# A change to a kernel

A Trainium2 kernel in raw Bass. Each change is traced through the code before it is run; then its result is given, and at the end why.

## The inputs

From the reference program:

~~~python
D_MODEL = 1024
BATCH = 1
SEQ = 1024
DEPTH = 2
DEC_BATCH = 8
DEC_SEQ = 4
PAST_LEN = 256
PAGE_SIZE = 128
N_A_LAYERS = DEPTH // 2
N_B_LAYERS = DEPTH - N_A_LAYERS
D_RNN = D_MODEL
N_LRU_BLOCKS = 8
LRU_BLOCK = D_RNN // N_LRU_BLOCKS
LRU_C = 8.0
CONV_A_WIDTH = 4
N_HEADS = 16
HEAD_DIM = D_MODEL // N_HEADS
D_FF = 3 * D_MODEL
CONV_F_WIDTH = 3
Q_BLOCK = 128
FORGET_BIAS_OFFSET = 3.0
RMS_EPS = 1e-6
kernel_name = "yoco_hawk_fox_convffn_step"
~~~

The reference program's inputs, by name, type and shape:

~~~text
x_prompt: float32 [1, 1024, 1024]
x_sample: float32 [8, 4, 1024]
cache_k: float32 [20, 128, 16, 64]
cache_v: float32 [20, 128, 16, 64]
cache_logf: float32 [20, 128, 16]
state_lru_h: float32 [1, 8, 1024]
state_lru_conv: float32 [1, 8, 3, 1024]
state_ffn_conv: float32 [2, 8, 2, 3072]
page_table: int32 [8, 2]
norm_a_g: float32 [1, 1024]
w_a_in: float32 [1, 1024, 2048]
conv_a_w: float32 [1, 4, 1024]
conv_a_b: float32 [1, 1024]
w_a_gate: float32 [1, 8, 128, 256]
b_a_gate: float32 [1, 8, 256]
lru_lambda: float32 [1, 1024]
w_a_out: float32 [1, 1024, 1024]
norm_f_g: float32 [2, 1024]
w_f_in: float32 [2, 1024, 6144]
conv_f_w: float32 [2, 3, 3072]
conv_f_b: float32 [2, 3072]
w_f_out: float32 [2, 3072, 1024]
norm_kv_g: float32 [1024]
w_kv: float32 [1024, 2064]
b_forget: float32 [16]
norm_b_g: float32 [1, 1024]
w_q: float32 [1, 1024, 1024]
w_o: float32 [1, 1024, 1024]
norm_out_g: float32 [1024]
~~~

## The kernel

This version passes the check below. Parts that the changes do not touch are left out, as marked.

~~~python
from contextlib import ExitStack
import numpy as np
import concourse.bass as bass
from concourse import mybir
F32 = mybir.dt.float32
F32R = mybir.dt.float32r
BF16 = mybir.dt.bfloat16
I32 = mybir.dt.int32
ALU = mybir.AluOpType
ACT = mybir.ActivationFunctionType
P = 128
D = 1024
KT = D // P
SEQ = 1024
DB, DS = 8, 4
NS = DB * DS
T = SEQ + NS
CH = T // 3
TAIL = SEQ - 2 * CH
NH, HD = 16, 64
NHP = NH // 2
PAST, PAGE = 256, 128
NPG = PAST // PAGE
# ... lines 24 to 27 left out
NQB = SEQ // P
# ... lines 29 to 31 left out
SCALE = HD ** -0.5
DK = PAST + NS
YCHUNKS = [(0, 384), (384, 768), (768, 1056)]
B_CONSTS = 6 + DB * NPG
UNITS = 1 + 2 * NQB
J_AOUT, J_F0 = 2 * KT, 3 * KT
def rec_job(n):
    return max(2 * n - 1, 0)
def branch_job(n):
    return min(2 * n + 2, J_AOUT - 1)
J_FG = J_F0 + FSTEPS * FJ
J_QKV = J_FG + 1
# ... lines 44 to 54 stand in the diff
        base = (nc.sbuf_base + 31) // 32 * 32
        end = [base]
        def at(name, shape, dt, offset):
            return nc.alloc_sbuf_tensor_at(name, shape, dt, offset=offset)
        def region(floats):
# ... lines 60 to 63 left out
        def sem(name):
            return ctx.enter_context(nc.semaphore(name))
        o_x7 = end[0] + 4 * (KT - 1) * T
        X = at("X", [P, KT, T], F32, region(KT * T))
        o_x = region(2 * KT * T)
        end_x = o_x + 8 * KT * T
        XH = at("XH", [P, KT, T], F32R, o_x)
        XL = at("XL", [P, KT, T], F32R, o_x + 4 * KT * T)
        o_y = region(2 * KT * T)
# ... lines 73 to 78 left out
        RS = at("RS", [P, T], F32, region(T))
# ... lines 80 to 86 left out
        rcol = at("rcol", [P, 16], F32, region(16))
# ... lines 88 to 100 left out
        XCH = at("XCH", [P, T], F32R, o); o += 4 * T
# ... lines 102 to 106 left out
        SQ = [GR[:, 0, :], GR[:, 1, :], GI[:, 0, :], GI[:, 1, :], TM[:, 0, :], TM[:, 1, :], U[:, 0, :], U[:, 1, :]]
# ... lines 108 to 126 left out
        fos = at("fos", [P, FT, DB, WF - 1], F32, o_s + 4 * 136)
        o = o_y
        QS = at("QS", [P, T], F32, o); o += 4 * T
        KS = at("KS", [P, T], F32, o); o += 4 * T
        QHL, KHH, KLL = [], [], []
        for h in range(2):
            QHL.append(at(f"QHL{h}", [P, SEQ], F32R, o)); o += 4 * SEQ
            KHH.append(at(f"KHH{h}", [P, SEQ], F32R, o)); o += 4 * SEQ
# ... lines 135 to 146 stand in the diff
        DFc = at("DFc", [P, DK], F32, o); o += 4 * DK
        SEL = at("SEL", [P, 2 * NS], F32, o); o += 8 * NS
        QD = at("QD", [P, DB, 2, DS], F32, o); o += 8 * NS
        assert o <= end_y
        CC = at("CC", [P, DB, PAST], F32, o_u)
        QXd = at("QXd", [P, DB, DB * 2 * DS + 2 * DS], F32, o_c)
        QX = QXd[:, :, :].rearrange("p a b -> p (a b)")[:, 0:2 * NS * DB].rearrange("p (b c) -> p b c", b=DB)
        DM = at("DM", [2 * NS, DK], F32, o_c + 4 * 576)
        VN = at("VN", [NS, P], F32, o_p + 8 * SEQ)
        PTD = at("PTD", [P, 3 * 2 * NS], F32, o_p + 8 * SEQ + 4 * P)
# ... lines 157 to 164 left out
        nmax = at("nmax", [P, UNITS], F32, o_t)
        lsum = at("lsum", [P, UNITS], F32, o_t + 4 * 32)
        linv = at("linv", [P, UNITS], F32, o_t + 4 * 64)
        bfg = at("bfg", [NH, 1], F32, o_t + 4 * 96)
        identB = at("identB", [P, P], BF16, o_t + 4 * 128)
        maskB = at("maskB", [P, P], BF16, o_t + 4 * 192)
        psum = ctx.enter_context(nc.psum_tensor("psum", [P, 8, 512], F32))
        def acc(slot):
# ... lines 173 to 180 stand in the diff
        w_gained, w_hi, w_ready = sem("w_gained"), sem("w_hi"), sem("w_ready")
        job_done, acc_read = sem("job_done"), sem("acc_read")
        x_hi, x_lo, sq_done, sq_sum = sem("x_hi"), sem("x_lo"), sem("sq_done"), sem("sq_sum")
        ms_done, sqrt_done, rstd_ready = sem("ms_done"), sem("sqrt_done"), sem("rstd_ready")
        gw_hi, gw_lo, lam_step = sem("gw_hi"), sem("gw_lo"), sem("lam_step")
        a_pad, a_win, a_rows, a_conv = sem("a_pad"), sem("a_win"), sem("a_rows"), sem("a_conv")
        xc_done, xc_hi, xc_lo = sem("xc_done"), sem("xc_hi"), sem("xc_lo")
        gate_mm, gate_rd = sem("gate_mm"), sem("gate_rd")
# ... lines 189 to 198 left out
        h_done, h_hi, h_lo, f_out = sem("h_done"), sem("h_hi"), sem("h_lo"), sem("f_out")
        b_const, fg_one, fg_step, fg_act = sem("b_const"), sem("fg_one"), sem("fg_step"), sem("fg_act")
        lf_ready, lf_out, nf_out = sem("lf_ready"), sem("lf_out"), sem("nf_out")
        lnt, lnx, df_mm, df_rd, qx_zero = sem("lnt"), sem("lnx"), sem("df_mm"), sem("df_rd"), sem("qx_zero")
        nf_ld, sel_ld, mask_ready = sem("nf_ld"), sem("sel_ld"), sem("mask_ready")
        logits_seen, probs_seen = sem("logits_seen"), sem("probs_seen")
        cc_ld = [sem(f"cc_ld{b}") for b in range(DB)]
        q_hi, q_lo, k_hi, k_lo, qd_done = sem("q_hi"), sem("q_lo"), sem("k_hi"), sem("k_lo"), sem("qd_done")
# ... lines 207 to 213 stand in the diff
        y_mm, y_evicted, y_squared, y_summed = sem("y_mm"), sem("y_evicted"), sem("y_squared"), sem("y_summed")
        y_col, y_root, y_rcol, y_rs = sem("y_col"), sem("y_root"), sem("y_rcol"), sem("y_rs")
        def wait(eng, s, v):
            if not isinstance(v, int) or v > 0:
                eng.wait_ge(s, v)
        def wait_apart(eng, s, v, seen):
            eng.wait_ge(s, v)
            if not isinstance(v, int):
                eng.sem_inc(seen, 1)
# ... lines 223 to 231 left out
        def load_weights(sp, src, first, per=0, step=0):
# ... lines 233 to 236 left out
        def hi_weights(act, first, per=0, step=0):
            first, per, step = fixed(first, per, step)
            if first >= J_END:
                return
            J, par, (n, gained) = first + per * step, first % 2, shape_of(first)
            if gained:
                act.wait_ge(w_gained, J - J_FG + 1)
            else:
                act.wait_ge(raw_ld[par], 16 * (first // 2 + 1 + per // 2 * step))
            wait(act, job_done, J - 1)
            nc.scalar.activation(WH[:, par, 0:n], WR[:, par, 0:n], ACT.Copy).then_inc(w_hi, 1)
        def lo_weights(dve, first, per=0, step=0):
            first, per, step = fixed(first, per, step)
            if first >= J_END:
                return
            J, par, (n, _) = first + per * step, first % 2, shape_of(first)
            dve.wait_ge(w_hi, J + 1)
            nc.vector.tensor_tensor(WL[:, par, 0:n], WR[:, par, 0:n], WH[:, par, 0:n].bitcast(F32),
                                    ALU.subtract).then_inc(w_ready, 1)
# ... lines 256 to 338 left out
        def scaled(dve, slot, out):
            return nc.vector.tensor_tensor(thirds(out), acc(slot), thirds(RS[:, :]), ALU.mult)
        block = ctx.enter_context(nc.Block())
        @block.sync
        def _(sp):
# ... lines 344 to 426 left out
            def pair(c, t):
                hp, u0, last = c + 2 * t, UNITS * c + 2 * UNITS * t, c == NHP - 1
                if c == 0:
                    keys_twice(0, 0, 0)
                sp.wait_ge(acc_read, J_QKV + 3 * c + 3 + 6 * t)
                sp.dma_start(outs["v"][hp], VS[:, :]).then_inc(v_out, 16)
                wait(sp, s_read, u0)
                sp.dma_start(NF[:, :], ins["nf"][2 * hp, :].partition_broadcast(P)).then_inc(nf_ld, 16)
                if not last:
                    load_weights(sp, ins["wqkv"][hp + 1, 1], J_QKV + 3 * c + 4, 6, t)
                sp.wait_ge(qk_done, u0 + 1)
                load_cache("cv", hp)
# ... lines 439 to 449 stand in the diff
                    load_weights(sp, ins["wqkv"][hp + 2, 0], J_QKV + 3 * c + 6, 6, t)
                if not last:
                    sp.wait_ge(acc_read, J_QKV + 3 * c + 5 + 6 * t)
                    sp.dma_start(outs["k"][hp + 1], KS[:, :]).then_inc(k_out, 16)
# ... lines 454 to 523 left out
        def _(act):
# ... lines 525 to 544 left out
            nc.scalar.activation(rcol[0:NS, 8:9], psum[0:NS, 6, 8:9], ACT.Sqrt,
                                 bias=cvec[0:NS, 0:1]).then_inc(root_ready, 1)
            act.wait_ge(rs_t, 2)
            nc.scalar.activation(RS[:, 512:SEQ], psum[:, 6, :], ACT.Copy).then_inc(rs_act, 1)
            def conv_hi(n):
                act.wait_ge(xc_done, 2 * (n + 1))
                wait(act, gate_mm, 3 * n)
                nc.scalar.activation(XCH[:, :], XC[:, n % 2, 0:T], ACT.Copy).then_inc(xc_hi, 1)
            def gate_sigmoids(n):
                if n >= 2:
                    act.wait_ge(scan_done, n - 1)
                for c in range(3):
                    act.wait_ge(gate_mm, 3 * n + c + 1)
                    for bank, out, bias in ((6, GR, 5), (7, GI, 6)):
                        nc.scalar.activation(out[:, n % 2, c * CH:(c + 1) * CH], psum[:, bank, 0:CH],
                                             ACT.Sigmoid, bias=apar[:, n, bias:bias + 1]).then_inc(gate_rd, 1)
            def gate_tanh(n):
                act.wait_ge(gate_rd, 6 * (n + 1))
                act.wait_ge(lam_step, 5)
                nc.scalar.activation(TM[:, n % 2, :], GR[:, n % 2, :], ACT.Tanh,
                                     scale=clam[:, n, 1:2]).then_inc(tanh_done, 1)
            def gate_exp(n):
                nc.scalar.activation(GR[:, n % 2, :], GR[:, n % 2, :], ACT.Exp,
                                     scale=clam[:, n, 0:1]).then_inc(a0_done, 1)
            def coefficients(n, weights=None):
                act.wait_ge(mm2_done, n + 1)
                nc.scalar.activation(GR[:, n % 2, :], GR[:, n % 2, :], ACT.Sqrt,
                                     scale=-1.0).then_inc(root_done, 1)
                if weights is not None:
                    hi_weights(act, weights)
                nc.scalar.activation(TM[:, n % 2, 0:SEQ], TM[:, n % 2, 0:SEQ], ACT.Identity,
                                     bias=cvec[:, 1:2], scale=-1.0).then_inc(a_done, 1)
                nc.scalar.activation(aS[:, n, :, 1:], TM[:, n % 2, SEQ:T].rearrange("p (b r) -> p b r", r=DS),
                                     ACT.Identity, bias=cvec[:, 1:2], scale=-1.0).then_inc(a_done, 1)
# ... lines 579 to 584 stand in the diff
                else:
                    act.wait_ge(job_done, J_AOUT)
                act.wait_ge(y_done, 2 * (n + 1))
                nc.scalar.activation(YH[:, n, :], X[:, n, :], ACT.Copy).then_inc(y_hi, 1)
# ... lines 589 to 604 stand in the diff
                y_split_hi(n)
            gate_sigmoids(KT - 1)
            gate_tanh(KT - 1)
            gate_exp(KT - 1)
            for n in range(4, 6):
                y_split_hi(n)
            coefficients(KT - 1)
# ... lines 612 to 666 left out
            def queries_hi(c, t, h):
                act.wait_ge(acc_read, J_QKV + 3 * c + 1 + 6 * t)
                if c > 0:
                    act.wait_ge(qk_done, UNITS * (c - 1) + 1 + (h + 1) * NQB + 2 * UNITS * t)
                nc.scalar.activation(QHL[h][HALF[h], :], QS[HALF[h], 0:SEQ], ACT.Copy).then_inc(q_hi, 1)
            def keys_hi(c, t, h):
                act.wait_ge(acc_read, J_QKV + 3 * c + 2 + 6 * t)
                if c > 0:
                    act.wait_ge(qk_done, UNITS * (c - 1) + 1 + (h + 1) * NQB + 2 * UNITS * t)
# ... lines 676 to 684 stand in the diff
            def pair(c, t):
                hp, u0 = c + 2 * t, UNITS * c + 2 * UNITS * t
                def jq(r):
                    return J_QKV + 3 * c + r, 6, t
# ... lines 689 to 695 stand in the diff
                        keys_hi(c, t, 1)
                    if v == Q_SLOT and c < NHP - 1:
                        queries_hi(c + 1, t, 0)
                    if v == K_SLOT and c < NHP - 1:
                        keys_hi(c + 1, t, 0)
                    if v < UNITS:
                        rows, n = (2 * NS, DK) if v == 0 else (P, P * (UNIT_OF[v][1] + 1))
                        act.wait_ge(s_read, u0 + v + 1)
                        nc.scalar.activation(SB[0:rows, v % 2, 0:n], SB[0:rows, v % 2, 0:n], ACT.Exp,
                                             bias=nmax[0:rows, v:v + 1], scale=-1.0,
                                             accum_out=lsum[0:rows, v:v + 1]).then_inc(e_done, 1)
                    if v == 0:
# ... lines 708 to 745 stand in the diff
                hi_weights(act, J_O + d + 2)
                split_hi(act, 3, d, res_done, d + 1, gain=4)
            root(act, 3)
            ffn_layer(1)
            def y_sqrt(c):
# ... lines 751 to 754 left out
                nc.scalar.activation(rcol[:, col:col + full], bank[:, col:col + full], ACT.Sqrt,
                                     bias=cvec[:, 0:1]).then_inc(y_root, 1)
                if full < 3:
                    nc.scalar.activation(rcol[0:NS, 8:9], bank[0:NS, 8:9], ACT.Sqrt,
                                         bias=cvec[0:NS, 0:1]).then_inc(y_root, 1)
# ... lines 760 to 768 left out
        def _(pe):
            def stream_ready(p):
                return lambda k: pe.wait_ge(x_lo, KT * p + k + 1)
            def gate_chunk(n, c):
# ... lines 773 to 779 left out
                cols = slice(c * CH, (c + 1) * CH)
# ... lines 781 to 863 left out
            def pair(c, t):
                u0, last = UNITS * c + 2 * UNITS * t, c == NHP - 1
                steps = [] if last else [(r, k) for r in range(3) for k in range(KT)]
                def project():
# ... lines 868 to 870 left out
                    first = J_QKV + 3 * (c + 1) + r
                    if k == 0:
                        pe.wait_ge(w_ready, first + 1 + 6 * t)
                        pe.wait_ge(acc_read, first + 6 * t)
                    mm = k_step(k, 0, first % 2, XH, XL, KT)
                    if k == KT - 1:
                        mm.then_inc(job_done, 1)
# ... lines 878 to 884 stand in the diff
                    mm.then_inc(v_t, 1)
                    nc.tensor.transpose(O_ps[0:NS, 0:P], VS[:, SEQ:T], ident[:, :]).then_inc(v_t, 1)
                def logits(v):
                    if v > 0 or c > 0:
                        pe.wait_ge(s_read, u0 + v)
                    if v == 0:
                        pe.wait_ge(df_rd, 1)
                        pe.wait_ge(sel_ld, 16 * (c + 1) + 32 * t)
                        pe.wait_ge(qd_done, 4 * (c + 1) + 8 * t)
                        nc.tensor.matmul(S_ps[0:2 * NS, 0:DK], SEL[:, :], DFc[:, :], start=True, stop=False,
                                         skip_group_check=True)
                        for b in range(DB):
# ... lines 897 to 899 left out
                        nc.tensor.matmul(S_ps[0:2 * NS, PAST:DK], QD[:, :, :, :].rearrange("p b h j -> p (b h j)"),
                                         KS[:, SEQ:T], start=False, stop=True,
                                         skip_group_check=True).then_inc(qk_done, 1)
# ... lines 903 to 910 left out
                    q, n = slice(P * i, P * (i + 1)), P * (i + 1)
                    kll = KLL1_last if last and h == 1 else KLL[h]
                    for a in range(0, n, 512):
                        b = min(a + 512, n)
                        for y, part in ((KHH[h], 0), (kll, 1)):
                            nc.tensor.matmul(S_ps[:, a:b], QHL[h][:, q], y[:, a:b], start=(part == 0),
                                             stop=False, skip_group_check=True)
# ... lines 918 to 968 stand in the diff
                    if v == 0:
# ... lines 970 to 979 stand in the diff
            ffn_layer(1)
            J, par = J_END - 1, (J_END - 1) % 2
            def y_columns(c):
                pe.wait_ge(y_summed, c + 1)
                a, b = YCHUNKS[c]
                tiles = range(a // P, (b + P - 1) // P)
                for i in tiles:
                    m = min(P, b - P * i)
                    mm = nc.tensor.matmul(psum[0:m, 6 + c % 2, i:i + 1], RS[:, P * i:P * i + m], ones[:, 0:1],
                                          start=(i == tiles[0]), stop=(i == tiles[-1]), skip_group_check=True)
                mm.then_inc(y_col, 1)
            def y_spread(c):
                pe.wait_ge(y_rcol, c + 1)
                a, b = YCHUNKS[c]
                for i in range(a // P, (b + P - 1) // P):
                    m = min(P, b - P * i)
                    mm = nc.tensor.transpose(psum[:, 3 * (1 - par) + c, P * i - a:P * i - a + m],
# ... lines 997 to 1000 left out
            for c, (a, b) in enumerate(YCHUNKS):
                for k in range(FT):
                    wh, wl = WH[:, par, k * P:(k + 1) * P], WL[:, par, k * P:(k + 1) * P]
                    for w, h, part in ((wh, FYH, 0), (wh, FYL, 1), (wl, FYH, 2)):
                        mm = nc.tensor.matmul(psum[:, 3 * par + c, 0:b - a], w, h[:, k, a:b],
                                              start=(k == 0 and part == 0), stop=(k == FT - 1 and part == 2),
                                              skip_group_check=True)
# ... lines 1008 to 1017 left out
        def _(dve):
# ... lines 1019 to 1049 left out
            def rec_in(n):
                J, b = rec_job(n), n % 2
                dve.wait_ge(job_done, J + 1)
                if n >= 2:
                    dve.wait_ge(a_rows, 2 * (n - 1))
                scaled_in(dve, J % 2, RB[:, b, :], WA - 1, DS + WA - 1).then_inc(acc_read, 1)
                lo_weights(dve, J + 2)
# ... lines 1057 to 1079 left out
            def conv_lo(n):
                dve.wait_ge(xc_hi, n + 1)
                nc.vector.tensor_tensor(XCL[:, :], XC[:, n % 2, 0:T], XCH[:, :].bitcast(F32),
                                        ALU.subtract).then_inc(xc_lo, 1)
            def complement(n):
                dve.wait_ge(tanh_done, n + 1)
                dve.wait_ge(a0_done, n + 1)
                nc.vector.scalar_tensor_tensor(TM[:, n % 2, :], GR[:, n % 2, :], 1.0, TM[:, n % 2, :],
                                               ALU.add, ALU.mult).then_inc(m_done, 1)
            def minus_square(n):
                dve.wait_ge(m_done, n + 1)
                nc.vector.scalar_tensor_tensor(GR[:, n % 2, :], TM[:, n % 2, :], 2.0, TM[:, n % 2, :],
                                               ALU.subtract, ALU.mult).then_inc(mm2_done, 1)
            def i_times_xc(n):
                dve.wait_ge(gate_rd, 6 * (n + 1))
                nc.vector.tensor_tensor(GI[:, n % 2, :], GI[:, n % 2, :], XC[:, n % 2, 0:T],
                                        ALU.mult).then_inc(ix_done, 1)
            def branch_in(n):
                J = branch_job(n)
                dve.wait_ge(job_done, J + 1)
                scaled(dve, J % 2, U[:, n % 2, :]).then_inc(acc_read, 1)
                lo_weights(dve, J + 2)
            def state(n):
# ... lines 1103 to 1118 left out
            def branch_y(n):
                b = n % 2
                dve.wait_ge(br_gelu, n + 1)
                dve.wait_ge(h_dec, 2 * (n + 1))
                nc.vector.tensor_tensor(X[:, n, 0:SEQ], U[:, b, 0:SEQ], X[:, n, 0:SEQ], ALU.mult).then_inc(y_done, 1)
                nc.vector.tensor_tensor(X[:, n, SEQ:T].rearrange("p (b r) -> p b r", r=DS),
                                        U[:, b, SEQ:T].rearrange("p (b r) -> p b r", r=DS),
                                        bS[:, n, :, 1:], ALU.mult).then_inc(y_done, 1)
            def y_split_lo(n):
                dve.wait_ge(y_hi, n + 1)
                nc.vector.tensor_tensor(YL[:, n, :], X[:, n, :], YH[:, n, :].bitcast(F32),
                                        ALU.subtract).then_inc(y_lo, 1)
            rec_in(0)
            conv(0)
# ... lines 1133 to 1149 stand in the diff
                branch_y(n)
            for n in range(4):
                y_split_lo(n)
            complement(KT - 1)
            minus_square(KT - 1)
            y_split_lo(4)
            y_split_lo(5)
            i_times_xc(KT - 1)
# ... lines 1158 to 1162 left out
            for d in range(KT):
                J = J_AOUT + d
# ... lines 1165 to 1289 left out
            def keys_lo(c, t, h):
# ... lines 1291 to 1293 left out
                if c == NHP - 1 and h == 1:
                    dve.wait_ge(q_lo, 2 * NHP)
                    dve.wait_ge(qd_done, 4 * NHP)
                kll = KLL1_last if c == NHP - 1 and h == 1 else KLL[h]
                nc.vector.tensor_tensor(kll[HALF[h], :], KS[HALF[h], 0:SEQ],
# ... lines 1299 to 1307 stand in the diff
                    decode_queries(0, 0)
                    queries_lo(0, 0, 0)
# ... lines 1310 to 1358 stand in the diff
                dve.wait_ge(o_hi, d + 1)
                nc.vector.tensor_tensor(YL[:, d, :], X[:, d, :], YH[:, d, :].bitcast(F32),
                                        ALU.subtract).then_inc(o_lo, 1)
            for d in range(KT):
                dve.wait_ge(job_done, J_O + d + 1)
                nc.vector.tensor_tensor(thirds(X[:, d, :]), acc((J_O + d) % 2), thirds(XH[:, d, :].bitcast(F32)),
                                        ALU.add).then_inc(acc_read, 1)
                lo_weights(dve, J_O + d + 2)
# ... lines 1367 to 1418 left out
    keys, t = np.arange(PAST), np.arange(PAGE)
# ... lines 1420 to 1447 left out
def kernel(x_prompt, x_sample, cache_k, cache_v, cache_logf, state_lru_h, state_lru_conv, state_ffn_conv,
# ... lines 1449 to 1496 left out
    ins = {n: nc.dram_tensor(f"in_{n}", v.shape, mybir.dt.from_np(v.dtype), kind="ExternalInput").ap()
           for n, v in arrays.items()}
    ins["nf"] = nc.dram_tensor("nf_scratch", (NH, SEQ), F32).ap()
# ... lines 1500 to 1518 left out
~~~

## The check

Each version is built for the chip and then run in the instruction-level simulator with its race detector on. The run must end, and the outputs must be finite and agree with the reference within bounds. A version can fail by a data race, a semaphore race, a deadlock, NaN or inf, wrong values, a read of memory that it has not written, or a refusal by the build. The simulator fills memory that was never written with NaN and refuses most reads of bytes that still belong to an earlier tile.

## Change 1, to the kernel above

~~~diff
--- before.py
+++ after.py
@@ -44,11 +44,12 @@
 J_O = J_QKV + 3 * NHP
 J_F1 = J_O + KT
 J_END = J_F1 + FSTEPS * FJ
-BLOCKS = [7, 0, 6, 1, 5, 2, 4, 3]
+BLOCKS = [7, 6, 1, 0, 5, 4, 3, 2]
 UNIT_OF = [None] + [(h, i) for h in range(2) for i in BLOCKS]
 SPLIT_SLOTS = [1, 7, 14]
 Q_SLOT, K_SLOT = 11, 15
-KSTEPS = [2, 1, 2] + [1] * 14 + [3, 2]
+KSTEPS = [2, 1, 1, 1, 2, 1] + [1] * 6 + [2, 1, 1, 1, 1, 2, 2]
+PVS = 1 + NQB
 def hybrid_step_kernel(nc, ins, outs):
     ctx = ExitStack()
     with ctx:
@@ -135,12 +136,12 @@
         KLL.append(at("KLL0", [P, SEQ], F32R, o)); o += 4 * SEQ
         KLL.append(at("KLL1", [P, SEQ], F32R, o_x7))
         KLL1_last = at("KLL1_last", [P, SEQ], F32R, o_y)
-        VH = at("VH", [P, NQB, P], F32R, o); o += 4 * SEQ
-        VL = at("VL", [P, NQB, P], F32R, o); o += 4 * SEQ
+        NF_last = at("NF_last", [P, SEQ], F32, o_y + 4 * T)
+        VV = at("VV", [P, NQB, 4, HD], F32R, o); o += 8 * SEQ
         SB = at("SB", [P, 2, SEQ], F32, o); o += 8 * SEQ
         o_p = o
-        PTH = [at("PTH0", [P, SEQ], F32R, o_p), at("PTH1", [P, SEQ], F32R, o_p + 12 * SEQ)]
-        PTL = [at("PTL0", [P, SEQ], F32R, o_p + 4 * SEQ), at("PTL1", [P, SEQ], F32R, o_p + 8 * SEQ)]
+        PTH = at("PTH", [P, NQB, 2, P], F32R, o_p)
+        PTL = at("PTL", [P, NQB, 2, P], F32R, o_p + 8 * SEQ)
         VS = at("VS", [P, T], F32, o_p + 12 * SEQ)
         o += 12 * SEQ + 4 * T
         NF = at("NF", [P, SEQ], F32, o); o += 4 * SEQ
@@ -173,8 +174,21 @@
             return psum[:, 3 * slot:3 * slot + 3, 0:CH]
         S_ps = psum[:, 3:5, :].rearrange("p a b -> p (a b)")
         T_ps = psum[:, 5:7, :].rearrange("p a b -> p (a b)")
+        T_alt = psum[:, 0:2, :].rearrange("p a b -> p (a b)")
         O_ps = psum[:, 7, :]
         HALF = [slice(0, HD), slice(HD, P)]
+        def t_unit(c, v):
+            return T_alt if c == NHP - 1 and v % 2 == 0 else T_ps
+        def pt_unit(buf, v):
+            return buf[:, 0:UNIT_OF[v][1] + 1, v % 2, :]
+        def t_blocks(c, v):
+            i = UNIT_OF[v][1]
+            return t_unit(c, v)[:, 0:P * (i + 1)].rearrange("p (k q) -> p k q", q=P)
+        def o_double(d):
+            return O_ps[:, 2 * P * (d % 2):2 * P * (d % 2 + 1)]
+        def out_double(d, hp):
+            h, i = UNIT_OF[2 * d + 2]
+            return X[HALF[h], hp, P * i:P * (i + 2)]
         gain_ld, ones_ld, const_ld, gw_ld = sem("gain_ld"), sem("ones_ld"), sem("const_ld"), sem("gw_ld")
         x_ld = [sem(f"x_ld{n}") for n in range(KT)]
         raw_ld = [sem("raw_ld0"), sem("raw_ld1")]
@@ -207,7 +221,7 @@
         v_t, v_hi, v_lo, vn_rd = sem("v_t"), sem("v_hi"), sem("v_lo"), sem("vn_rd")
         qk_done, s_read, e_done, rl_done = sem("qk_done"), sem("s_read"), sem("e_done"), sem("rl_done")
         p_norm, t_done, pt_hi, pt_lo = sem("p_norm"), sem("t_done"), sem("pt_hi"), sem("pt_lo")
-        pv_done, o_read = sem("pv_done"), sem("o_read")
+        pv_done, o_half, o_read = sem("pv_done"), sem("o_half"), sem("o_read")
         k_out, v_out, kh_dup, kl_dup = sem("k_out"), sem("v_out"), sem("kh_dup"), sem("kl_dup")
         o_hi, o_lo, res_done = sem("o_hi"), sem("o_lo"), sem("res_done")
         yo_done, y_out = sem("yo_done"), sem("y_out")
@@ -439,11 +453,15 @@
                 if not last:
                     sp.dma_start(SEL[:, :], ins["sel"][hp + 1]).then_inc(sel_ld, 16)
                     load_weights(sp, ins["wqkv"][hp + 1, 2], J_QKV + 3 * c + 5, 6, t)
-                    sp.wait_ge(pv_done, u0 + 1)
+                    sp.wait_ge(pv_done, PVS * c + 1 + 2 * PVS * t)
                     load_cache("ck", hp + 1)
                 keys_twice(c, t, 1)
-                sp.wait_ge(s_read, u0 + 1 + NQB)
-                sp.dma_start(NF[:, :], ins["nf"][2 * hp + 1, :].partition_broadcast(P)).then_inc(nf_ld, 16)
+                if last:
+                    sp.wait_ge(k_out, 16 * NHP)
+                else:
+                    sp.wait_ge(s_read, u0 + 1 + NQB)
+                sp.dma_start((NF_last if last else NF)[:, :],
+                             ins["nf"][2 * hp + 1, :].partition_broadcast(P)).then_inc(nf_ld, 16)
                 if c == NHP - 2:
                     load_weights(sp, ins["wo"][0], J_O)
                 elif not last:
@@ -579,6 +597,8 @@
             def branch(n):
                 act.wait_ge(acc_read, branch_job(n) + 1)
                 nc.scalar.activation(U[:, n % 2, :], U[:, n % 2, :], ACT.Gelu_apprx_tanh).then_inc(br_gelu, 1)
+                if 0 < n < KT - 1:
+                    nc.scalar.activation(rcol[:, 11:12], rcol[:, 10:11], ACT.Sigmoid)
             def y_split_hi(n):
                 if n < KT - 1:
                     act.wait_ge(x_free, n + 1)
@@ -589,16 +609,23 @@
             hi_weights(act, 2)
             hi_weights(act, 3)
             conv_hi(0)
-            for n in range(KT - 1):
-                gate_sigmoids(n)
-                if n == 0:
-                    conv_hi(1)
+            gate_sigmoids(0)
+            conv_hi(1)
+            gate_tanh(0)
+            gate_exp(0)
+            hi_weights(act, branch_job(0) + 2)
+            gate_sigmoids(1)
+            hi_weights(act, rec_job(2) + 2)
+            coefficients(0)
+            branch(0)
+            for n in range(1, KT - 1):
+                if n > 1:
+                    gate_sigmoids(n)
                 gate_tanh(n)
-                if n > 0:
+                if n > 1:
                     hi_weights(act, rec_job(n + 1) + 2)
                 gate_exp(n)
-                if n > 0:
-                    conv_hi(n + 1)
+                conv_hi(n + 1)
                 coefficients(n, branch_job(n) + 2)
                 branch(n)
             for n in range(4):
@@ -676,9 +703,9 @@
                     act.wait_ge(kh_dup, 16 * (2 * c - 1 + h) + 64 * t)
                 nc.scalar.activation(KHH[h][HALF[h], :], KS[HALF[h], 0:SEQ], ACT.Copy).then_inc(k_hi, 1)
             def values_hi(c, t):
-                wait(act, pv_done, UNITS * c + 2 * UNITS * t)
+                wait(act, pv_done, PVS * c + 2 * PVS * t)
                 act.wait_ge(v_t, 1 + 2 * c + 4 * t)
-                nc.scalar.activation(VH[:, :, :].rearrange("p a b -> p (a b)"), T_ps[:, 0:SEQ],
+                nc.scalar.activation(VV[:, :, 1:3, :], T_ps[:, 0:SEQ].rearrange("p (a h d) -> p a h d", h=2, d=HD),
                                      ACT.Copy).then_inc(v_hi, 1)
                 act.wait_ge(v_t, 2 + 2 * c + 4 * t)
                 nc.scalar.activation(VN[:, :], O_ps[0:NS, 0:P], ACT.Copy).then_inc(vn_rd, 1)
@@ -689,7 +716,7 @@
                 if c == 0:
                     queries_hi(0, 0, 0)
                     keys_hi(0, 0, 0)
-                for v in range(UNITS + 2):
+                for v in range(UNITS + 3):
                     if v == 2:
                         queries_hi(c, t, 1)
                     if v == 3:
@@ -708,38 +735,36 @@
                         values_hi(c, t)
                     if v == 1:
                         act.wait_ge(t_done, u0 + v)
-                        nc.scalar.activation(PTD[:, 0:4 * NS], T_ps[:, 0:4 * NS], ACT.Copy)
-                        nc.scalar.activation(PTD[0:NS, 4 * NS:6 * NS], T_ps[0:NS, 4 * NS:6 * NS],
+                        T0 = t_unit(c, 0)
+                        nc.scalar.activation(PTD[:, 0:4 * NS], T0[:, 0:4 * NS], ACT.Copy)
+                        nc.scalar.activation(PTD[0:NS, 4 * NS:6 * NS], T0[0:NS, 4 * NS:6 * NS],
                                              ACT.Copy).then_inc(pt_hi, 1)
                     elif 2 <= v <= UNITS:
-                        n = P * (UNIT_OF[v - 1][1] + 1)
                         act.wait_ge(t_done, u0 + v)
-                        act.wait_ge(pv_done, u0 + max(v - 2, 1))
-                        if v == 2:
-                            act.wait_ge(v_out, 16 * (c + 1) + 32 * t)
-                        nc.scalar.activation(PTH[(v - 1) % 2][:, 0:n], T_ps[:, 0:n],
-                                             ACT.Copy).then_inc(pt_hi, 1)
-                    if v >= 2:
-                        act.wait_ge(pv_done, u0 + v - 1)
-                        if v == 2:
-                            for h in range(2):
-                                rows = slice(HD * h, HD * (h + 1))
-                                o_d = O_ps[rows, 0:2 * NS].rearrange("p (b h j) -> p b h j", h=2, j=DS)
-                                last_ = nc.scalar.activation(
-                                    X[rows, hp, SEQ:T].rearrange("p (b j) -> p b j", j=DS),
-                                    o_d[:, :, h, :], ACT.Copy)
-                            last_.then_inc(o_read, 1)
-                        else:
-                            h, i = UNIT_OF[v - 2]
-                            nc.scalar.activation(X[HD * h:HD * (h + 1), hp, P * i:P * (i + 1)],
-                                                 O_ps[0:HD, 0:P], ACT.Copy).then_inc(o_read, 1)
+                        if v >= 4 and v % 2 == 0:
+                            act.wait_ge(pv_done, PVS * c + v // 2 + 2 * PVS * t)
+                        nc.scalar.activation(pt_unit(PTH, v - 1), t_blocks(c, v - 1), ACT.Copy).then_inc(pt_hi, 1)
+                    if v == 3:
+                        act.wait_ge(pv_done, PVS * c + 1 + 2 * PVS * t)
+                        for h in range(2):
+                            o_d = O_ps[HALF[h], 0:2 * NS].rearrange("p (b h j) -> p b h j", h=2, j=DS)
+                            last_ = nc.scalar.activation(X[HALF[h], hp, SEQ:T].rearrange("p (b j) -> p b j", j=DS),
+                                                         o_d[:, :, h, :], ACT.Copy)
+                        last_.then_inc(o_half, 1)
+                    elif v >= 5 and v % 2:
+                        d = (v - 5) // 2
+                        h = UNIT_OF[2 * d + 2][0]
+                        act.wait_ge(pv_done, PVS * c + d + 2 + 2 * PVS * t)
+                        nc.scalar.activation(out_double(d, hp), o_double(d)[HALF[1 - h], :],
+                                             ACT.Copy).then_inc(o_half, 1)
                     if v in SPLIT_SLOTS and c < NHP - 1:
                         hi_weights(act, *jq(4 + SPLIT_SLOTS.index(v)))
             over_pairs(act, pair)
             hi_weights(act, J_O + 1)
             act.wait_ge(k_out, 16 * NHP)
             act.wait_ge(v_out, 16 * NHP)
-            act.wait_ge(o_read, UNITS * NHP)
+            act.wait_ge(o_half, PVS * NHP)
+            act.wait_ge(o_read, NQB * NHP)
             for d in range(KT):
                 nc.scalar.activation(YH[:, d, :], X[:, d, :], ACT.Copy).then_inc(o_hi, 1)
             for d in range(KT):
@@ -878,7 +903,8 @@
                 def values():
                     pe.wait_ge(acc_read, J_QKV + 3 * c + 3 + 6 * t)
                     wait(pe, pt_lo, (UNITS - 1) * (c + 2 * t))
-                    wait(pe, o_read, u0)
+                    wait(pe, o_half, PVS * c + 2 * PVS * t)
+                    wait(pe, o_read, NQB * c + 2 * NQB * t - 1 if c else 0)
                     for kb in range(NQB):
                         mm = nc.tensor.transpose(T_ps[:, P * kb:P * (kb + 1)], VS[:, P * kb:P * (kb + 1)],
                                                  ident[:, :])
@@ -918,51 +944,72 @@
                     nc.tensor.matmul(S_ps[:, n - P:n], identB[:, :], maskB[:, :], start=False, stop=True,
                                      skip_group_check=True).then_inc(qk_done, 1)
                 def turn(v):
+                    to = t_unit(c, v)
+                    if v == (1 if last else 0):
+                        pe.wait_ge(v_lo, c + 1 + 2 * t)
                     if v == 0:
-                        pe.wait_ge(v_lo, c + 1 + 2 * t)
                         wait_apart(pe, p_norm, u0 + v + 1, probs_seen)
                         for g in range(2):
-                            nc.tensor.transpose(T_ps[:, 2 * NS * g:2 * NS * (g + 1)],
+                            nc.tensor.transpose(to[:, 2 * NS * g:2 * NS * (g + 1)],
                                                 SB[0:2 * NS, 0, PAGE * g:PAGE * (g + 1)],
                                                 ident[0:2 * NS, 0:2 * NS])
-                        nc.tensor.transpose(T_ps[0:NS, 4 * NS:6 * NS], SB[0:2 * NS, 0, PAST:DK],
+                        nc.tensor.transpose(to[0:NS, 4 * NS:6 * NS], SB[0:2 * NS, 0, PAST:DK],
                                             ident[0:2 * NS, 0:2 * NS]).then_inc(t_done, 1)
                         return
-                    if v == 1:
+                    other = v - 2 if last else v - 1
+                    if other == 0:
                         pe.wait_ge(pt_hi, u0 + 1)
-                    else:
-                        pe.wait_ge(pt_lo, (UNITS - 1) * c + v - 1 + 2 * (UNITS - 1) * t)
+                    elif other > 0:
+                        pe.wait_ge(pt_lo, (UNITS - 1) * c + other + 2 * (UNITS - 1) * t)
                     pe.wait_ge(p_norm, u0 + v + 1)
                     for kb in range(UNIT_OF[v][1] + 1):
-                        mm = nc.tensor.transpose(T_ps[:, P * kb:P * (kb + 1)],
+                        mm = nc.tensor.transpose(to[:, P * kb:P * (kb + 1)],
                                                  SB[:, v % 2, P * kb:P * (kb + 1)], ident[:, :])
                     mm.then_inc(t_done, 1)
-                def product(v):
-                    if v == 0:
-                        pe.wait_ge(pt_hi, u0 + 1)
-                        pe.wait_ge(vn_rd, c + 1 + 2 * t)
-                        nc.tensor.matmul(O_ps[:, 0:2 * NS], VN[:, :], PTD[0:NS, 4 * NS:6 * NS],
-                                         start=True, stop=False, skip_group_check=True)
-                        for b in range(DB):
-                            pe.wait_ge(cc_ld[b], 32 * (2 * c + 2) + 128 * t)
-                            for g in range(NPG):
-                                cols = slice(2 * NS * g + 2 * DS * b, 2 * NS * g + 2 * DS * (b + 1))
-                                mm = nc.tensor.matmul(O_ps[:, 2 * DS * b:2 * DS * (b + 1)],
-                                                      CC[:, b, PAGE * g:PAGE * (g + 1)], PTD[:, cols],
-                                                      start=False, stop=(b == DB - 1 and g == NPG - 1),
-                                                      skip_group_check=True)
-                        mm.then_inc(pv_done, 1)
-                        return
+                def decode_product():
+                    pe.wait_ge(pt_hi, u0 + 1)
+                    pe.wait_ge(vn_rd, c + 1 + 2 * t)
+                    nc.tensor.matmul(O_ps[:, 0:2 * NS], VN[:, :], PTD[0:NS, 4 * NS:6 * NS],
+                                     start=True, stop=False, skip_group_check=True)
+                    for b in range(DB):
+                        pe.wait_ge(cc_ld[b], 32 * (2 * c + 2) + 128 * t)
+                        for g in range(NPG):
+                            cols = slice(2 * NS * g + 2 * DS * b, 2 * NS * g + 2 * DS * (b + 1))
+                            mm = nc.tensor.matmul(O_ps[:, 2 * DS * b:2 * DS * (b + 1)],
+                                                  CC[:, b, PAGE * g:PAGE * (g + 1)], PTD[:, cols],
+                                                  start=False, stop=(b == DB - 1 and g == NPG - 1),
+                                                  skip_group_check=True)
+                    mm.then_inc(pv_done, 1)
+                def product(d):
+                    v = 2 * d + 2
                     h, i = UNIT_OF[v]
                     pe.wait_ge(pt_lo, (UNITS - 1) * c + v + 2 * (UNITS - 1) * t)
-                    pe.wait_ge(o_read, u0 + v)
-                    cols = slice(HD * h, HD * (h + 1))
-                    for kb in range(i + 1):
-                        keys = slice(P * kb, P * (kb + 1))
-                        for x, y, part in ((VH, PTH, 0), (VH, PTL, 1), (VL, PTH, 2)):
-                            mm = nc.tensor.matmul(O_ps[0:HD, 0:P], x[:, kb, cols], y[v % 2][:, keys],
-                                                  start=(kb == 0 and part == 0), stop=(kb == i and part == 2))
+                    if d == 0:
+                        pe.wait_ge(o_half, PVS * c + 1 + 2 * PVS * t)
+                    wait(pe, o_read, NQB * c + d - 1 + 2 * NQB * t if c or d > 1 else 0)
+                    for kb in range(i + 2):
+                        b = 0 if kb <= i else 1
+                        vv = VV[:, kb, 2 * h:2 * h + 2, :].rearrange("p a d -> p (a d)")
+                        for y, part in ((PTH, 0), (PTL, 1)):
+                            mm = nc.tensor.matmul(o_double(d)[:, P * b:2 * P], vv,
+                                                  y[:, kb, b:2, :].rearrange("p a q -> p (a q)"),
+                                                  start=(kb == 0 and part == 0), stop=(kb == i + 1 and part == 1),
+                                                  skip_group_check=True)
                     mm.then_inc(pv_done, 1)
+                if last:
+                    logits(0)
+                    values()
+                    logits(1)
+                    for v in range(1, UNITS + 2):
+                        if v + 1 < UNITS:
+                            logits(v + 1)
+                        if v <= UNITS:
+                            turn(v - 1)
+                        if v == 2:
+                            decode_product()
+                        elif v >= 4 and v % 2 == 0:
+                            product((v - 4) // 2)
+                    return
                 for v in range(UNITS + 2):
                     if v < UNITS:
                         logits(v)
@@ -970,10 +1017,12 @@
                         values()
                     for _ in range(KSTEPS[v]):
                         project()
+                    if v == 2:
+                        decode_product()
+                    elif v >= 4 and v % 2 == 0:
+                        product((v - 4) // 2)
                     if 1 <= v <= UNITS:
                         turn(v - 1)
-                    if v >= 2:
-                        product(v - 2)
             over_pairs(pe, pair)
             for d in range(KT):
                 job(pe, J_O + d, 0, 0, YH, YL, before_k=(lambda k: pe.wait_ge(o_lo, k + 1)) if d == 0 else None)
@@ -1133,17 +1182,22 @@
             rec_in(1)
             conv_lo(0)
             conv(1)
-            for n in range(KT - 1):
-                if n == 0:
-                    conv_lo(1)
-                    complement(0)
-                    minus_square(0)
-                else:
+            conv_lo(1)
+            complement(0)
+            minus_square(0)
+            i_times_xc(0)
+            branch_in(0)
+            rec_in(2)
+            conv(2)
+            state(0)
+            branch_y(0)
+            for n in range(1, KT - 1):
+                if n > 1:
                     rec_in(n + 1)
                     conv(n + 1)
-                    complement(n)
-                    minus_square(n)
-                    conv_lo(n + 1)
+                complement(n)
+                minus_square(n)
+                conv_lo(n + 1)
                 i_times_xc(n)
                 branch_in(n)
                 state(n)
@@ -1299,9 +1353,13 @@
                                         KHH[h][HALF[h], :].bitcast(F32), ALU.subtract).then_inc(k_lo, 1)
             def values_lo(c, t):
                 dve.wait_ge(v_hi, c + 1 + 2 * t)
-                nc.vector.tensor_tensor(VL[:, :, :].rearrange("p a b -> p (a b)"), T_ps[:, 0:SEQ],
-                                        VH[:, :, :].rearrange("p a b -> p (a b)").bitcast(F32), ALU.subtract
-                                        ).then_inc(v_lo, 1)
+                nc.vector.tensor_tensor(VV[:, :, 0:4:3, :], T_ps[:, 0:SEQ].rearrange("p (a h d) -> p a h d", h=2, d=HD),
+                                        VV[:, :, 1:3, :].bitcast(F32), ALU.subtract).then_inc(v_lo, 1)
+            def add_halves(c, t, d):
+                h = UNIT_OF[2 * d + 2][0]
+                x = out_double(d, c + 2 * t)
+                dve.wait_ge(o_half, PVS * c + d + 2 + 2 * PVS * t)
+                nc.vector.tensor_tensor(x, o_double(d)[HALF[h], :], x, ALU.add).then_inc(o_read, 1)
             def pair(c, t):
                 hp, u0 = c + 2 * t, UNITS * c + 2 * UNITS * t
                 if c == 0:
@@ -1310,49 +1368,79 @@
                     keys_lo(0, 0, 0)
                 else:
                     v_in(c, t)
-                for v in range(UNITS + 1):
-                    if v < UNITS:
-                        rows, n = (2 * NS, DK) if v == 0 else (P, P * (UNIT_OF[v][1] + 1))
-                        wait(dve, t_done, u0 + max(v - 1, 0))
-                        if v in (1, 1 + NQB):
-                            dve.wait_ge(nf_ld, 16 * (2 * c + 1 + (v > 1)) + 64 * t)
-                        wait_apart(dve, qk_done, u0 + v + 1, logits_seen)
-                        nc.vector.tensor_tensor_reduce(
-                            SB[0:rows, v % 2, 0:n], S_ps[0:rows, 0:n], DM[:, :] if v == 0 else NF[:, 0:n],
-                            -SCALE, 3.0e38, ALU.add, ALU.min, nmax[0:rows, v:v + 1]).then_inc(s_read, 1)
-                    if v - 1 in SPLIT_SLOTS and c < NHP - 1:
-                        lo_weights(dve, J_QKV + 3 * c + 4 + SPLIT_SLOTS.index(v - 1), 6, t)
-                    if v == 5 and c < NHP - 1:
-                        dve.wait_ge(job_done, J_QKV + 3 * c + 4 + 6 * t)
-                        scaled(dve, 0, QS[:, :]).then_inc(acc_read, 1)
-                    if v == 13 and c < NHP - 1:
-                        dve.wait_ge(job_done, J_QKV + 3 * c + 5 + 6 * t)
-                        dve.wait_ge(k_out, 16 * (c + 1) + 32 * t)
-                        scaled(dve, 0, KS[:, :]).then_inc(acc_read, 1)
-                    if v < UNITS:
-                        dve.wait_ge(e_done, u0 + v + 1)
-                        nc.vector.reciprocal(linv[0:rows, v:v + 1], lsum[0:rows, v:v + 1]).then_inc(rl_done, 1)
-                        dve.wait_ge(rl_done, u0 + v + 1)
-                        nc.vector.tensor_scalar(SB[0:rows, v % 2, 0:n], SB[0:rows, v % 2, 0:n],
-                                                linv[0:rows, v:v + 1], None, ALU.mult).then_inc(p_norm, 1)
-                    if v == 0:
-                        values_lo(c, t)
-                    if v >= 2:
-                        m = P * (UNIT_OF[v - 1][1] + 1)
-                        dve.wait_ge(pt_hi, u0 + v)
-                        dve.wait_ge(pv_done, u0 + max(v - 2, 1))
-                        nc.vector.tensor_tensor(PTL[(v - 1) % 2][:, 0:m], T_ps[:, 0:m],
-                                                PTH[(v - 1) % 2][:, 0:m].bitcast(F32), ALU.subtract
-                                                ).then_inc(pt_lo, 1)
+                def maximum(v):
+                    rows, n = (2 * NS, DK) if v == 0 else (P, P * (UNIT_OF[v][1] + 1))
+                    bias = DM if v == 0 else NF_last if c == NHP - 1 and v > NQB else NF
+                    wait(dve, t_done, u0 + max(v - 1, 0))
+                    if v in (1, 1 + NQB):
+                        dve.wait_ge(nf_ld, 16 * (2 * c + 1 + (v > 1)) + 64 * t)
+                    wait_apart(dve, qk_done, u0 + v + 1, logits_seen)
+                    nc.vector.tensor_tensor_reduce(
+                        SB[0:rows, v % 2, 0:n], S_ps[0:rows, 0:n], bias[0:rows, 0:n],
+                        -SCALE, 3.0e38, ALU.add, ALU.min, nmax[0:rows, v:v + 1]).then_inc(s_read, 1)
+                def normalise(v):
+                    rows, n = (2 * NS, DK) if v == 0 else (P, P * (UNIT_OF[v][1] + 1))
+                    dve.wait_ge(e_done, u0 + v + 1)
+                    nc.vector.reciprocal(linv[0:rows, v:v + 1], lsum[0:rows, v:v + 1]).then_inc(rl_done, 1)
+                    dve.wait_ge(rl_done, u0 + v + 1)
+                    nc.vector.tensor_scalar(SB[0:rows, v % 2, 0:n], SB[0:rows, v % 2, 0:n],
+                                            linv[0:rows, v:v + 1], None, ALU.mult).then_inc(p_norm, 1)
+                def probs_lo(v):
+                    if v == 1:
+                        dve.wait_ge(v_out, 16 * (c + 1) + 32 * t)
+                    dve.wait_ge(pt_hi, u0 + v + 1)
+                    nc.vector.tensor_tensor(pt_unit(PTL, v), t_blocks(c, v), pt_unit(PTH, v).bitcast(F32),
+                                            ALU.subtract).then_inc(pt_lo, 1)
+                def spread(v):
                     if v == 2:
                         queries_lo(c, t, 1)
                     if v == 3:
                         keys_lo(c, t, 1)
-                    if v == Q_SLOT and c < NHP - 1:
+                if c == NHP - 1:
+                    for v in range(UNITS + 4):
+                        if v < UNITS:
+                            maximum(v)
+                        if v == 0:
+                            add_halves(c - 1, t, NQB - 1)
+                        if v == 1:
+                            values_lo(c, t)
+                        if v >= 6 and v % 2 == 0:
+                            add_halves(c, t, (v - 6) // 2)
+                        if 1 <= v <= UNITS:
+                            normalise(v - 1)
+                        if 3 <= v <= UNITS + 1:
+                            probs_lo(v - 2)
+                        spread(v)
+                    return
+                for v in range(UNITS + 1):
+                    if v < UNITS:
+                        maximum(v)
+                    if v == 0 and c > 0:
+                        add_halves(c - 1, t, NQB - 1)
+                    if v >= 6 and v % 2 == 0:
+                        add_halves(c, t, (v - 6) // 2)
+                    if v - 1 in SPLIT_SLOTS:
+                        lo_weights(dve, J_QKV + 3 * c + 4 + SPLIT_SLOTS.index(v - 1), 6, t)
+                    if v == 5:
+                        dve.wait_ge(job_done, J_QKV + 3 * c + 4 + 6 * t)
+                        scaled(dve, 0, QS[:, :]).then_inc(acc_read, 1)
+                    if v < UNITS:
+                        normalise(v)
+                    if v == 12:
+                        dve.wait_ge(job_done, J_QKV + 3 * c + 5 + 6 * t)
+                        dve.wait_ge(k_out, 16 * (c + 1) + 32 * t)
+                        scaled(dve, 0, KS[:, :]).then_inc(acc_read, 1)
+                    if v == 0:
+                        values_lo(c, t)
+                    if v >= 2:
+                        probs_lo(v - 1)
+                    spread(v)
+                    if v == Q_SLOT:
                         queries_lo(c + 1, t, 0)
                         decode_queries(c + 1, t)
-                    if v == K_SLOT and c < NHP - 1:
+                    if v == K_SLOT:
                         keys_lo(c + 1, t, 0)
+                add_halves(c, t, NQB - 2)
             over_pairs(dve, pair)
             lo_weights(dve, J_O + 1)
             for d in range(KT):
~~~

### Trace

1. Diff in order.
- BLOCKS is reordered, KSTEPS is changed, and PVS = 9 is added.
- NF_last sits at o_y+4T. VV replaces VH and VL. PTH fills o_p..o_p+8·SEQ and PTL fills o_p+8·SEQ..o_p+16·SEQ.
- T_alt (banks 0-1), o_double (halves of bank 7) and out_double are new. o_half is a new semaphore.
- sync: pv_done thresholds move to PVS, and the last NF load goes to NF_last.
- ACT: a dummy Sigmoid on rcol, a reordered recurrent prologue, the VV write, the PT copies, and half copies that increment o_half.
- PE: values, turn, decode_product, a paired product, and a separate loop for the last pair.
- DVE: a reordered prologue, values_lo, add_halves, and maximum, normalise and probs_lo as functions.

2. Step counts. The new KSTEPS is 2+1+1+1+2+1 = 8, plus six 1s = 14, plus 2+1+1+1+1+2+2 = 10, giving 24 = 3·KT over 19 slots (v = 0..18). This is the number of (r, k) steps. The first eight finish at v=5, where DVE takes job_done for Q. Sixteen are reached by v=12, where KS is evicted. The counts agree.

3. Arithmetic of the paired product. For d=0, v=2, h=0, i=6, and unit 1 holds block 7. Unit 2 is PTH index 0 and unit 1 is index 1. kb 0..6 writes 256 columns, and kb=7 has b=1 and writes the upper 128. out_double is X[0:64, hp, 768:1024], blocks 6 and 7. VV slots 0 and 3 are lo and 1 and 2 are hi, so h=0 gives [lo, hi] and h=1 gives [hi, lo]. ACT copies HALF[1-h] into X at HALF[h], and DVE adds HALF[h]. DVE then has one PSUM and one SBUF input, which is legal. The values are right.

4. Counts. pv_done is 1 (decode) + 8 = 9 = PVS. o_half is 1 at v=3 and 8 at v=5,7..19, and `range(UNITS + 3)` ends at 19. For a pair that is not last, adds are d=0..5 at v=6..16, then `add_halves(c, t, NQB - 2)`, then d=7 in the next pair's v=0. The last pair reaches v=20, which is d=7. The final ACT waits of 9·NHP and 8·NHP can be met.

5. Reuse of PTH. At v=4 ACT writes unit 3 into index 1 after `pv_done` ≥ 9c+2, meaning product(0) is done. At v=17 it writes unit 16 into index 0 behind the v=16 wait for pv_done 9c+8, which is product(6). The next pair's first write stands behind values_hi's wait for 9c. PTH is covered. DVE's PTL write inherits this through pt_hi.

6. Recurrent prologue: can it deadlock? branch_in(0) takes job 2, and its lo_weights(4) needs ACT's hi_weights(4), which stands after gate_exp(0). rec_in(2) takes job 3, and its lo_weights(5) needs hi_weights(5), which comes after gate_sigmoids(1) and before coefficients(0). state(0) comes later on DVE. No printed wait closes a cycle; conv, state and the PE body are left out. The dummy Sigmoid reads `rcol[:, 10:11]`, whose writer is not printed, so that read stays open.

7. PTL against its aliases. VN is at o_p+8·SEQ for 512 bytes. PTD is at o_p+8·SEQ+512 for 768 bytes, so relative bytes 512..1279. PTL starts at relative 0, with each kb 1024 bytes and each index 512. Unit 1 has index 1, so kb=0 writes relative bytes 512..1023. These are PTD's bytes. Who holds that write back until decode_product has read PTD?

8. Pairs that are not last. At PE v=2 the order is logits(2), decode_product(), turn(1). DVE's probs_lo(1) waits pt_hi ≥ u0+2, which follows t_done ≥ u0+2, which follows turn(1). The Trainium skill's TensorE page says matmuls start and complete in program order, so turn(1)'s completion comes after decode_product's. Here the overlap is ordered.

9. The last pair. The loop body at v=2 is `logits(3)`, then `turn(v - 1)` = turn(1), and only then `decode_product()`. The order is reversed. turn(1) has other = -1 and waits p_norm ≥ u0+2, not pv_done. ACT at v=2 waits t_done ≥ u0+2, skips its pv_done wait (`v >= 4`), and writes PTH unit 1, making pt_hi u0+2. DVE at its v=3 runs three calls up to the PTL write:
- maximum(3) waits t_done u0+2 and qk_done u0+4, and logits(3) was issued before turn(1).
- normalise(2) waits e_done u0+3, from ACT's exp(2) at v=2.
- probs_lo(1) waits v_out and pt_hi u0+2, then writes PTL.

None of these follows decode_product. The removed `dve.wait_ge(pv_done, ...)` and ACT's removed `max(v - 2, 1)` had tied the PTL write to the decode product.

10. Could another wait close it? ACT's pv_done wait is at v=3, after its exp(3) and its unit 2 copy, and probs_lo(1) needs neither. spread(2) calls queries_lo(c, t, 1), whose body is left out, but it splits queries and is no natural place for pv_done. keys_lo at spread(3) comes after probs_lo(1). v_out concerns only VS. So PE reads `PTD[:, cols]` in the sixteen cache matmuls, and `PTD[0:NS, ...]` in the first one, while DVE may write the same bytes. For g=0, PTD columns 0..63, and for g=1 columns 64..127, lie exactly in the 512 bytes that unit 1's kb=0 writes. The accesses are unordered.

11. Bank 7. product(d) waits o_read ≥ 8c+d-1, so adds 0..d-2 are done. Take c=0, d=2: it needs one add, so add 1 may still be pending. Product 2 writes columns 0..255 of bank 7. DVE's add_halves(1) reads columns 256..511 of that bank on the same partitions. On DVE, product(2)'s pt_lo comes from probs_lo(6) at v=7 and add(1) follows at v=8, so pt_lo does not order them either. The PSUM page of the Trainium skill says a TensorE write and a VectorE read in one bank and quadrant collide even in disjoint columns. The same gap lies in values(), which for c>0 waits only 8c-1 adds before writing O_ps[0:NS, 0:P]. This is a second fault of the same kind, and it is met in earlier pairs.

12. T_alt. In the last pair no projection uses banks 0-2. With the even unit in banks 0-1 and the odd in 5-6, turn(v) waits for pt_lo of v-2. values() uses T_ps before turn(1), which waits v_lo. NF_last waits k_out 16·NHP before overwriting the KS range, though KS's decode columns lie at o_y+4T+4·SEQ, beyond its 4·SEQ bytes. These close.

13. Weighing. The arithmetic and the counts hold. Two orderings are missing: bank 7 shared by halves in the pairs that are not last, and PTD against PTL in the last pair, where turn(1) comes ahead of decode_product. The second is a plain byte overlap that no printed wait orders, and it remains even if banks were judged by column. The unseen rcol column 10 is the only rival for an earlier stop. The forecast is a report from the race detector.

Verdict before the run: it fails with a data race (chance of passing: 6 in 100).

### Result

The version failed with a data race.

~~~text
PsumBankConflict: PSUM bank conflict (core 0): PE WRITE(psum) and the earlier DVE READ(psum) both use PSUM bank 7, partitions 0-31, and nothing orders them: the earlier instruction is DVE instruction #665 and engine PE is only synchronized with DVE instructions through #662.
Prior Instruction I-20599 : DVE TensorTensor wait:S[o_half]>=2 out=[dt.float32@X_49_set+768:[[8448, 64], [1, 256]]] in=[dt.float32@psum_set+3584:[[4096, 64], [1, 256]], dt.float32@X_49_set+768:[[8448, 64], [1, 256]]] op=AluOpType.add  update:S[o_read]++1
Current Instruction I-11325 :  PE Matmult wait:S[pt_lo]>=4 out=[dt.float32@psum_set+3840:[[4096, 128], [1, 256]]] in=[dt.float32r@PTH_103_set:[[2048, 128], [1, 256]], dt.float32r@VV_101_set:[[2048, 128], [1, 128]]] start_tensor_calc=True stop_tensor_calc=False tile_size=(128, 128) tile_position=(0, 0) 
~~~

## Trying a fix

Step 11: `o_half` ≥ 2 marks `add_halves` d=0, reading offset 3584. `pt_lo` ≥ 4 marks PE's `product(1)`, writing offset 3840, with no `o_read` wait. Both `o_read` thresholds rise by one; `probs_lo(1)` gains `pv_done` for step 9's overlap.

~~~diff
--- before.py
+++ after.py
@@ -905,5 +905,5 @@
                     wait(pe, pt_lo, (UNITS - 1) * (c + 2 * t))
                     wait(pe, o_half, PVS * c + 2 * PVS * t)
-                    wait(pe, o_read, NQB * c + 2 * NQB * t - 1 if c else 0)
+                    wait(pe, o_read, NQB * c + 2 * NQB * t)
                     for kb in range(NQB):
                         mm = nc.tensor.transpose(T_ps[:, P * kb:P * (kb + 1)], VS[:, P * kb:P * (kb + 1)],
@@ -987,5 +987,5 @@
                     if d == 0:
                         pe.wait_ge(o_half, PVS * c + 1 + 2 * PVS * t)
-                    wait(pe, o_read, NQB * c + d - 1 + 2 * NQB * t if c or d > 1 else 0)
+                    wait(pe, o_read, NQB * c + d + 2 * NQB * t)
                     for kb in range(i + 2):
                         b = 0 if kb <= i else 1
@@ -1389,4 +1389,5 @@
                     if v == 1:
                         dve.wait_ge(v_out, 16 * (c + 1) + 32 * t)
+                        dve.wait_ge(pv_done, PVS * c + 1 + 2 * PVS * t)
                     dve.wait_ge(pt_hi, u0 + v + 1)
                     nc.vector.tensor_tensor(pt_unit(PTL, v), t_blocks(c, v), pt_unit(PTH, v).bitcast(F32),
~~~

`product(d)` now follows add d-1, which DVE reaches at v=2d+4 after only `maximum(v)`, whose logits PE has already issued. `values()` follows the previous pair's last add, again behind `logits(0)` only. The `pv_done` wait meets `decode_product` in PE's slot 2. These counts close without a cycle. The left-out lines, such as `v_in` and the writer of rcol column 10, may still hide another fault. Chance of passing: 77 in 100.

The patched version passed the check.

The run confirms the patch as a whole; it was not run on a chip, and no run tested the `values()` or `pv_done` hunk alone. It cures the fault. It gives up overlap of `product(d)` with add d-1. The `values()` hunk orders more than the rule asks. The previous pair's last add has h=1 and reads partitions 64-127 of bank 7, while the last transpose of `values()`, its only write to that bank, goes to `O_ps[0:NS, 0:P]`, partitions 0-31. The hunk also holds back the `T_ps` transposes.

"at v=2d+4" fails for d=7 before the last pair: add 6 follows DVE's loop. It also fails for d=0, where the count names the previous pair's last add, at v=0. "behind `logits(0)` only" omits `v_in`.

## Why change 1 failed

The rule that decides the case comes from the message and the PSUM skill page: a TensorE write and a VectorE read in one bank and quadrant collide even at disjoint columns. On a chip the kernel can therefore end with status 1004 and wrong data (not run there).

The old kernel was protected by `pe.wait_ge(o_read, u0 + v)`. The one-behind count would suit separate memories, but both halves share a bank.

The trace in hindsight. The forecast of the trace was right. Step 11 decided it: it named bank 7, the one-behind `o_read` and the disjoint-column rule. It used d=2 with add 1; the first conflict met was d=1 with add 0.

Step 10 is false in part: "`PTD[0:NS, ...]` in the first one, while DVE may write the same bytes". That matmul reads relative bytes 1024..1279, and unit 1 writes 512..1023 and 1536..2047 there. The sixteen cache matmuls do overlap.

Step 11 is also false where it says "The same gap lies in values()". The count is one short of the previous pair's last add, but that add reads partitions 64-127 and `values()` writes partitions 0-31 of the bank, so they share no quadrant. The later writes of bank 7 on all partitions follow `turn(0)`, whose wait on `p_norm` comes after that add in DVE's order. The patched version orders the PTD overlap with its `pv_done` wait. Step 6 left `rcol[:, 10:11]` and the prologue open on unprinted lines; the failing run got past both to the first pair's attention. It did not reach the PTD overlap, which lies in the last pair.

To carry over. When alternating halves of one PSUM bank replace a single output buffer, check that each new TensorE write is ordered after every earlier read of either half in the quadrants it writes, for the first trips too, because the conflict rule goes by bank and quadrant. Reads in other quadrants of the bank do not conflict with it.
